# A change to a kernel

A Trainium2 kernel in Tile for eight cores. Each change is traced through the code before it is run; then its result is given, and at the end why.

## The inputs

From the reference program:

~~~python
D_MODEL = 2048
BATCH = 1
SEQ = 256
DEPTH = 1
HEAD_DIM = 128
MIX_WIDTH = D_MODEL
N_HEADS_TOTAL = MIX_WIDTH // HEAD_DIM
N_HEADS_SB = N_HEADS_TOTAL // 2
N_HEADS_DIL = N_HEADS_TOTAL - N_HEADS_SB
SB_WIDTH = N_HEADS_SB * HEAD_DIM
DIL_WIDTH = N_HEADS_DIL * HEAD_DIM
IN_WIDTH = 3 * (SB_WIDTH + DIL_WIDTH)
IN_SPLITS = (SB_WIDTH, 2 * SB_WIDTH, 3 * SB_WIDTH, 3 * SB_WIDTH + DIL_WIDTH, 3 * SB_WIDTH + 2 * DIL_WIDTH)
D_FF = -(-8 * D_MODEL // (3 * 256)) * 256
PLI_DIM = 256
BLOCK = 128
DIL_GROUPS = ((128, 1), (512, 4), (2048, 16))
NUM_BUCKETS = 32
MAX_DISTANCE = 2048
RMS_EPS = 1e-6
kernel_name = "hybrid_stickbreak_dilated_sandwich_trunk"
_first_inputs = setup_float32
_narrow_inputs = setup_float32
~~~

The reference program's inputs, by name, type and shape, before any split over the cores:

~~~text
x: bfloat16 [1, 256, 2048]
p: bfloat16 [1, 1, 256, 256]
ln_mix_pre: bfloat16 [1, 2048]
w_in: bfloat16 [1, 2048, 6144]
ln_head: bfloat16 [1, 2048]
w_out: bfloat16 [1, 2048, 2048]
ln_mix_post: bfloat16 [1, 2048]
rel_bias: bfloat16 [32, 8]
ln_ffn_pre: bfloat16 [1, 2048]
w_gate_up: bfloat16 [1, 2048, 11264]
w_down: bfloat16 [1, 5632, 2048]
ln_ffn_post: bfloat16 [1, 2048]
ln_pli: bfloat16 [1, 2048]
w_pli_gate: bfloat16 [1, 2048, 2048]
w_pli_proj: bfloat16 [1, 256, 2048]
~~~

## The kernel

This version passes the check below. Parts that the changes do not touch are left out, as marked.

~~~python
import math
import ml_dtypes
import numpy as np
import concourse.bass as bass
from concourse import mybir
BF = mybir.dt.bfloat16
F16 = mybir.dt.float16
F32 = mybir.dt.float32
ACT = mybir.ActivationFunctionType
ALU = mybir.AluOpType
AX = mybir.AxisListType
ENG = mybir.EngineType
CORES = ("core_a", "core_b", "hbm")
GROUPS = [list(range(8))]
P = 128
KT = 16
EPS = 1e-6
NEG = -1.0e30
HS = 2.0 ** -5
ZS = 1.0 / math.sqrt(128.0)
OUTSTANDING = 3
def input_shard_spec():
    return {
        "w_in": (None, None, "hbm"),
        "ln_head": (None, "hbm"),
        "w_out": (None, "hbm", None),
        "rel_bias": (None, ("core_a", "core_b")),
        "w_down": (None, CORES, None),
        "w_pli_gate": (None, None, CORES),
        "w_pli_proj": (None, None, CORES),
    }
def _bucket(d):
    if d < 16:
        return d
    v = 16 + int(np.float32(np.log(np.float32(d) / np.float32(16))) / np.float32(math.log(2048 / 16)) * np.float32(16))
    return min(v, 31)
def _tables():
    onehot = np.zeros((2, 32, 383), np.float32)
    lnc = np.full((2, 2, 383), NEG, np.float32)
    for j in range(383):
        d = j - 127
        if d > 0:
            lnc[0, :, j] = 0.0
        if d < 0:
            continue
        c = int(d <= 128) + int(d % 4 == 0) + int(d % 16 == 0)
        onehot[1, _bucket(d), j] = 1.0
        if c:
            lnc[1, :, j] = math.log(c)
    i = np.arange(P)
    ident = np.eye(P, dtype=np.float32)
    flip = (i[:, None] + i[None, :] == P - 1).astype(np.float32)
    tri = -(i[:, None] >= i[None, :]).astype(np.float32)
    f32 = np.zeros((2, P, 385), np.float32)
    f32[:, :, 0:P] = flip
    f32[0, :, P:2 * P] = tri
    f32[0, :, 2 * P:3 * P] = -1.0
    f32[0, :, 384] = EPS
    bf = np.zeros((2, P, P), np.float32)
    bf[1] = ident
    h16 = np.zeros((2, P, P), np.float32)
    h16[1] = math.sqrt(EPS)
    return (onehot.astype(ml_dtypes.bfloat16), lnc, f32, bf.astype(ml_dtypes.bfloat16), h16.astype(np.float16),
            ident.astype(ml_dtypes.bfloat16))
def kernel(tc, ins, outs):
    nc = tc.nc
# ... lines 67 to 74 left out
    order = tc.manual_schedule(engines={ENG.PE, ENG.Activation, ENG.DVE, ENG.Pool, ENG.SP})
    with (
# ... lines 77 to 82 left out
        tc.tile_pool(name="dr", bufs=1, space=bass.MemoryType.DRAM) as dp,
    ):
        def pair(shape, dt, nm):
            return [ap.tile(shape, dt, name=f"{nm}{h}") for h in range(2)]
# ... lines 87 to 101 left out
        with tc.collective(replica_groups=GROUPS, shared_outs=shared, sems=15) as cc, order:
            sems = iter(cc.sems)
            def allgather(dst, src, pat):
                s = next(sems)
                inc = cc.remote_dma_broadcast_einops(dst[:], src[:], remote_sem=s, repeat=pat)
                cc.wait_inc(s, inc, acquire=[dst[:]])
            def alltoall(dst, src):
                s = next(sems)
                inc = cc.remote_dma_broadcast_einops(
                    dst[:].rearrange("p r k t -> p r (k t)"), src[:].rearrange("p r k t -> p r (k t)"),
                    remote_sem=s, rearrange="R p S f -> S p R f")
                cc.wait_inc(s, inc, acquire=[dst[:]])
# ... lines 114 to 125 left out
            def after(d, e, why):
                tc.add_manual_dep(
                    d.ins, e.ins.name,
                    mybir.DependencyInfo(mybir.DependencyClass.Sync, mybir.DependencyReason.DATA), reason=why)
            def load(o, i, gate=None):
                d = nc.sync.dma_start(out=o, in_=i)
                if gate is not None:
                    after(d, gate, "bulk load behind a send")
                if len(bulk) >= OUTSTANDING:
                    after(d, bulk[-OUTSTANDING], "bulk loads leave room for exchanges")
                bulk.append(d)
            x = ins["x"]
            xt = [ep.tile([P, 2048], BF, name=f"xt{b}") for b in range(2)]
            cid = cp.tile([P, P], BF, name="cid")
            grow = cp.tile([P, P], BF, name="grow")
            nc.gpsimd.memset(grow[:], 0.0)
            relb = cp.tile([32, 2], BF, name="relb")
            onehot = cp.tile([32, 383], BF, name="onehot")
            lnc = cp.tile([2, 383], F32, name="lnc")
            nc.scalar.dma_start(out=cid[:], in_=id_d[:, :])
            for b in range(2):
                load(xt[b][:], x[0, b * P:(b + 1) * P, :])
            identb = cid[:]
            gains = ["ln_mix_pre", "ln_mix_post", "ln_ffn_pre", "ln_ffn_post", "ln_pli"]
            nc.scalar.dma_start(out=grow[0:16, :], in_=ins[gains[0]][0].rearrange("(k p) -> k p", p=P))
            nc.scalar.dma_start(out=relb[:], in_=ins["rel_bias"][:, :])
            nc.sync.dma_start(out=onehot[:], in_=onehot_d[bass.ds(par, 1), :, :].rearrange("a p n -> (a p) n"))
            nc.sync.dma_start(out=lnc[:], in_=lnc_d[bass.ds(par, 1), :, :].rearrange("a p n -> (a p) n"))
            cbf = cp.tile([P, P], BF, name="cbf")
            identd = cbf[:]
            cf32 = cp.tile([P, 385], F32, name="cf32")
            nc.gpsimd.dma_start(out=cf32[:], in_=f32_d[bass.ds(par_g, 1), :, :].rearrange("a p n -> (a p) n"))
            for i, g in enumerate(gains):
                if i:
                    nc.gpsimd.dma_start(out=grow[16 * i:16 * i + 16, :], in_=ins[g][0].rearrange("(k p) -> k p", p=P))
            lnh = ins["ln_head"][0].rearrange("(c p) -> c p", p=P)
            nc.gpsimd.dma_start(out=grow[80:82, :], in_=lnh[bass.ds(grp_g * 2, 2), :])
            flip = cf32[:, 0:P]
            tri = cf32[:, P:2 * P]
            negones = cf32[:, 2 * P:3 * P]
            epsh = cf32[:, 384:385]
            nc.gpsimd.dma_start(out=cbf[:], in_=bf_d[bass.ds(par_g, 1), :, :].rearrange("a p n -> (a p) n"))
            ones_s = cp.tile([P, P], F16, name="ones_s")
            nc.gpsimd.dma_start(out=ones_s[:], in_=h16_d[bass.ds(par_g, 1), :, :].rearrange("a p n -> (a p) n"))
            ones_1 = cp.tile([P, P], BF, name="ones_1")
            nc.vector.memset(ones_1[:], 1.0)
            ones_h = cp.tile([P, P], BF, name="ones_h")
            nc.vector.memset(ones_h[:], 1.0 / 128)
            ones_d = cp.tile([P, P], BF, name="ones_d")
            nc.vector.memset(ones_d[:], 1.0 / 2048)
            epst = cp.tile([P, 1], F32, name="epst")
            nc.vector.memset(epst[:], EPS)
            lnhs = cp.tile([P, 1], F32, name="lnhs")
            nc.vector.memset(lnhs[:], math.log(HS))
            nc.scalar.preload_act_table_set("natural_log_exp_and_others")
            w_in = ins["w_in"][0].rearrange("(k p) n -> p k n", p=P)
            win = []
            for s in range(3):
                t = ep.tile([P, KT, 256], BF, name=f"win{s}")
                for k in range(2):
                    load(t[:, 8 * k:8 * k + 8, :], w_in[:, 8 * k:8 * k + 8, bass.ds(grp * 256 + s * 1024, 256)])
                win.append(t)
            wout = []
            for s in range(2):
                t = wp.tile([P, 2048], BF, name=f"wout{s}")
                load(t[:], ins["w_out"][0, bass.ds(grp * 256 + s * P, P), :])
                wout.append(t)
            wgu = ins["w_gate_up"][0].rearrange("(k p) n -> p k n", p=P)
            gu_w = []
            for j, n in enumerate((256, 448)):
                gu_w.append((wp.tile([P, KT, n], BF, name=f"wg{j}"), wp.tile([P, KT, n], BF, name=f"wu{j}")))
            def load_gu(j, i, gate=None):
                c0, n, nch = ((0, 256, 2), (256, 448, 4))[j]
                t = gu_w[j][i]
                st = KT // nch
                for k in range(nch):
                    load(t[:, st * k:st * k + st, :],
                         wgu[:, st * k:st * k + st, bass.ds(pid * 704 + 5632 * i + c0, n)], gate=gate if k == 0 else None)
            load_gu(0, 0)
            load_gu(0, 1)
            def small(shape, dt=F32):
                return psm.tile(shape, dt, name="sm")
            def big(shape, dt=F32):
                return pb.tile(shape, dt, name="big")
            def rsqrt(dst, src, scale=1.0, bias=0.0, eps=None):
                nc.scalar.activation(out=dst, in_=src, func=ACT.Ln, scale=scale, bias=epst[:] if eps is None else eps)
                nc.scalar.activation(out=dst, in_=dst, func=ACT.Exp, scale=-0.5, bias=bias)
            def bck(a, n):
                return a.unsqueeze(2).to_broadcast([P, a.shape[1], n])
            ssx = cp.tile([P, 2, 4], F32, name="ssx")
            rx = cp.tile([P, 2], F32, name="rx")
            dg = [cp.tile([P, 2, P], BF, name=f"dg{b}") for b in range(2)]
            hT = ep.tile([P, KT, 256], F16, name="hT")
            gT = cp.tile([P, P], F32, name="gT")
            gT0 = cp.tile([P, 16], F32, name="gT0")
            def gain(i):
                return gT[:, 16 * i:16 * i + 16]
            def keep_warm(n):
                ps = big([P, P])
                for i in range(n):
                    nc.tensor.matmul(ps[:], lhsT=ones_1[:], rhs=ones_1[:], start=True, stop=True)
            keep_warm(60)
            junk = [ys[b][:].rearrange("p r k t -> p (r k t)") for b in range(2)]
            nc.scalar.activation(out=junk[0][:, 0:1024], in_=xt[0][:, 0:1024], func=ACT.Square, accum_out=ssx[:, 0, 0:1])
            nc.vector.scalar_tensor_tensor(out=junk[0][:, 1024:2048], in0=xt[0][:, 1024:2048], scalar=1.0,
                                           in1=xt[0][:, 1024:2048], op0=ALU.mult, op1=ALU.mult,
                                           accum_out=ssx[:, 0, 1:2])
            nc.vector.tensor_tensor(out=ssx[:, 0, 2:3], in0=ssx[:, 0, 0:1], in1=ssx[:, 0, 1:2], op=ALU.add)
            rsqrt(rx[:, 0:1], ssx[:, 0, 2:3], scale=1.0 / 2048, bias=lnhs[:])
            nc.scalar.activation(out=junk[1], in_=xt[1][:], func=ACT.Square, accum_out=ssx[:, 1, 2:3])
            rsqrt(rx[:, 1:2], ssx[:, 1, 2:3], scale=1.0 / 2048, bias=lnhs[:])
            gps = small([P, 16], BF)
            nc.tensor.transpose(gps[:], grow[0:16, :], cid[0:16, 0:16])
            nc.vector.tensor_copy(out=gT0[:], in_=gps[:])
            bv = cp.tile([2, 383], F32, name="bv")
            bvd = dp.tile([2, 512], F32, name="bvd")
            hank = cp.tile([P, 2, 256], F32, name="hank")
            def diag(b):
                nc.vector.tensor_scalar(out=dg[b][:, 0], in0=identb, scalar1=rx[:, b:b + 1], scalar2=None, op0=ALU.mult)
                nc.vector.scalar_tensor_tensor(out=dg[b][:, 1], in0=identb, scalar=rx[:, b:b + 1], in1=dg[b][:, 0],
                                               op0=ALU.mult, op1=ALU.subtract)
            def transpose_x(b, j):
                ps = big([P, 4, P])
                for k in range(4):
                    kt = 4 * j + k
                    for i in range(2):
                        nc.tensor.matmul(ps[:, k, :], lhsT=xt[b][:, kt * P:(kt + 1) * P], rhs=dg[b][:, i],
                                         start=(i == 0), stop=(i == 1))
                if j != 1:
                    nc.vector.tensor_tensor(out=hT[:, 4 * j:4 * j + 4, b * P:(b + 1) * P], in0=ps[:],
                                            in1=bck(gT0[:, 4 * j:4 * j + 4], P), op=ALU.mult)
                else:
                    for k in range(4):
                        kt = 4 * j + k
                        nc.scalar.activation(out=hT[:, kt, b * P:(b + 1) * P], in_=ps[:, k, :], func=ACT.Copy,
                                             scale=gT0[:, kt:kt + 1])
            diag(0)
            transpose_x(0, 0)
            transpose_x(0, 1)
            diag(1)
            transpose_x(0, 2)
            bv_ps = small([2, 383])
            nc.tensor.matmul(bv_ps[:], lhsT=relb[:], rhs=onehot[:], start=True, stop=True)
            nc.vector.tensor_tensor(out=bv[:], in0=bv_ps[:], in1=lnc[:], op=ALU.add)
            nc.gpsimd.dma_start(out=bvd[:, 0:383], in_=bv[:])
            bsrc = bvd[0:2, 0:256]
            nc.gpsimd.dma_start(out=hank[:], in_=bass.AP(tensor=bsrc.tensor, offset=bsrc.offset,
                                                         ap=[[1, P], [512, 2], [1, 256]]))
            transpose_x(0, 3)
            for j in range(4):
                transpose_x(1, j)
            xo = ep.tile([32, 2048], BF, name="xo")
            for h in range(2):
                nc.gpsimd.dma_start(out=xo[16 * h:16 * h + 16, :], in_=x[0, bass.ds(pid_g * 16 + h * P, 16), :])
            pt = ep.tile([P, 2, 256], BF, name="pt")
            nc.gpsimd.dma_start(out=pt[:], in_=ins["p"][0, 0].rearrange("(b p) n -> p b n", p=P))
            wpp = wp.tile([P, 2, 256], BF, name="wpp")
            nc.gpsimd.dma_start(out=wpp[:], in_=ins["w_pli_proj"][0].rearrange("(k p) n -> p k n", p=P))
            qkT = [ap.tile([P, 2, 256], F16, name=f"qk{s}") for s in range(2)]
            vt = ap.tile([P, 2, 256], F16, name="vt")
            def proj_qk(s, h, c):
                ps = big([P, P])
                for kt in range(KT):
                    nc.tensor.matmul(ps[:], lhsT=win[s][:, kt, c * P:(c + 1) * P], rhs=hT[:, kt, h * P:(h + 1) * P],
                                     start=(kt == 0), stop=(kt == KT - 1))
                nc.scalar.activation(out=qkT[s][:, c, h * P:(h + 1) * P], in_=ps[:], func=ACT.Copy,
                                     scale=(ZS / HS if s == 0 else 1.0 / HS))
            def proj_v(h):
                ps = big([P, 256])
                for kt in range(KT):
                    nc.tensor.matmul(ps[:], lhsT=hT[:, kt, h * P:(h + 1) * P], rhs=win[2][:, kt, :],
                                     start=(kt == 0), stop=(kt == KT - 1))
                nc.vector.tensor_scalar(out=vt[:, h], in0=ps[:], scalar1=1.0 / HS, scalar2=None, op0=ALU.mult)
            tT = cp.tile([P, 2, 2, 256], BF, name="tT")
            def bias_table():
                tb = small([P, 2, 256])
                nc.tensor.matmul(tb[:], lhsT=flip, rhs=hank[:], start=True, stop=True)
                nc.vector.tensor_copy(out=tT[:, 0], in_=tb[:])
                nc.vector.tensor_tensor(out=tT[:, 1], in0=tb[:], in1=tT[:, 0], op=ALU.subtract)
            st = {}
            def att_z(h):
                nb = h + 1
                z = pz.tile([P, 2, nb, P], F32, name="z")
                first = True
                for c in range(2):
                    q = qkT[0][:, c, h * P:(h + 1) * P]
                    for kb in range(nb):
                        off = (h - kb) * P
                        nc.tensor.matmul(z[:, c, kb], lhsT=qkT[1][:, c, kb * P:(kb + 1) * P], rhs=q, start=first,
                                         stop=False, skip_group_check=True)
                        first = False
                        for i in range(2):
                            nc.tensor.matmul(z[:, c, kb], lhsT=identb, rhs=tT[:, i, c, off:off + P], start=False,
                                             stop=(i == 1 and kb == nb - 1 and c == 1), skip_group_check=True)
                zq = pz.tile([P, 2, nb, P], F32, name="z")
                first = True
                for c in range(2):
                    nc.tensor.matmul(zq[:, c], lhsT=qkT[0][:, c, h * P:(h + 1) * P], rhs=qkT[1][:, c, 0:nb * P],
                                     start=first, stop=False, skip_group_check=True)
                    first = False
                    for kb in range(nb):
                        off = (h - kb) * P
                        for i in range(2):
                            nc.tensor.matmul(zq[:, c, kb], lhsT=tT[:, i, c, off:off + P], rhs=identb, start=False,
                                             stop=(i == 1 and kb == nb - 1 and c == 1), skip_group_check=True)
                az = tp.tile([P, 2, 2, P], F32, name="az")[:, :, 0:nb]
                nc.scalar.activation(out=az, in_=z[:], func=ACT.Abs)
                nc.scalar.activation(out=az, in_=az, func=ACT.Exp, scale=-1.0)
                nc.scalar.activation(out=az, in_=az, func=ACT.Ln, bias=1.0)
                mx = tp.tile([P, 2], F32, name="mx")
                nc.vector.tensor_reduce(out=mx[:], in_=zq[:].rearrange("p c k t -> p c (k t)"), axis=AX.X, op=ALU.max,
                                        negate=True)
                dm = tp.tile([P, 2, P], BF, name="dm")
                for c in range(2):
                    nc.vector.tensor_scalar(out=dm[:, c], in0=identd, scalar1=mx[:, c:c + 1], scalar2=None,
                                            op0=ALU.mult)
                sp = tp.tile([P, 2, 2, P], F32, name="sp")[:, :, 0:nb]
                nc.vector.scalar_tensor_tensor(out=sp, in0=z[:], scalar=0.0, in1=az, op0=ALU.max, op1=ALU.add)
                st[h] = z, sp, dm
            def att_tri(h):
                z, sp, dm = st[h]
                nb = h + 1
                for c in range(2):
                    for kb in range(nb):
                        nc.tensor.matmul(z[:, c, kb], lhsT=ones_1[:], rhs=dm[:, c], start=False, stop=False,
                                         skip_group_check=True)
                for c in range(2):
                    for kb in range(nb):
                        nc.tensor.matmul(z[:, c, kb], lhsT=tri, rhs=sp[:, c, kb], start=False,
                                         stop=(kb == nb - 1 and c == 1), skip_group_check=True)
                    if nb == 2:
                        nc.tensor.matmul(z[:, c, 0], lhsT=negones, rhs=sp[:, c, 1], start=False, stop=(c == 1),
                                         skip_group_check=True)
                a = tp.tile([P, 2, 2, P], F16, name="asb")[:, :, 0:nb]
                nc.scalar.activation(out=a, in_=z[:], func=ACT.Exp)
                st[h] = a
            def att_pv(h):
                a = st[h]
                nb = h + 1
                o_ps = small([P, 2, 2, P])
                for c in range(2):
                    for kb in range(nb):
                        nc.tensor.matmul(o_ps[:, 0, c], lhsT=vt[:, kb, c * P:(c + 1) * P], rhs=a[:, c, kb],
                                         start=(kb == 0), stop=(kb == nb - 1))
                for kb in range(nb):
                    nc.tensor.matmul(o_ps[:, 1], lhsT=ones_s[:], rhs=a[:, :, kb], start=(kb == 0), stop=(kb == nb - 1))
                sq = tp.tile([P, 2, 2, P], BF, name="hsq")
                nc.scalar.activation(out=sq[:], in_=o_ps[:], func=ACT.Square)
                st[h] = o_ps, sq
            oT = [ap.tile([P, 2, P], BF, name=f"oT{h}") for h in range(2)]
            def att_norm(h):
                o_ps, sq = st[h]
                ms = small([P, 2, P])
                for i in range(2):
                    nc.tensor.matmul(ms[:], lhsT=ones_h[:], rhs=sq[:, i], start=(i == 0), stop=(i == 1))
                r = tp.tile([P, 2, P], F32, name="hr_")
                rsqrt(r[:], ms[:], eps=epsh)
                for c in range(2):
                    nc.vector.scalar_tensor_tensor(out=oT[h][:, c], in0=o_ps[:, 0, c], scalar=gT[:, 80 + c:81 + c],
                                                   in1=r[:, c], op0=ALU.mult, op1=ALU.mult)
            def out_proj(h):
                for j in range(4):
                    ps = big([P, 4, P])
                    for k in range(4):
                        kt = 4 * j + k
                        for s in range(2):
                            nc.tensor.matmul(ps[:, k, :], lhsT=wout[s][:, kt * P:(kt + 1) * P], rhs=oT[h][:, s],
                                             start=(s == 0), stop=(s == 1))
                    dst = ys[h][:, :, 4 * j:4 * j + 4, :].rearrange("p r k t -> p k r t")
                    src = ps[:].rearrange("p k (r t) -> p k r t", r=8)
                    if j % 2:
                        nc.scalar.copy(out=dst, in_=src)
                    else:
                        nc.vector.tensor_copy(out=dst, in_=src)
                alltoall(yr[h], ys[h])
                sent["y", h] = cc.last_trigger
            sent = {}
            x2 = [ap.tile([P, KT, 16], F32, name=f"x2_{h}") for h in range(2)]
            xoT = ap.tile([P, 2, KT, 16], F32, name="xoT")
            gg = cp.tile([P, KT], F32, name="gg")
            xg = ap.tile([P, 2, KT, 16], F32, name="xg")
            def gains_t():
                gps = small([P, P], BF)
                nc.tensor.transpose(gps[:], grow[:], identb)
                nc.vector.tensor_copy(out=gT[:], in_=gps[:])
            def residual():
                nc.vector.tensor_tensor(out=gg[:], in0=gain(1), in1=gain(2), op=ALU.mult)
                xo_ps = small([P, KT, 32], BF)
                for kt in range(KT):
                    nc.tensor.transpose(xo_ps[:, kt, :], xo[:, kt * P:(kt + 1) * P], cid[0:32, 0:32])
                nc.vector.tensor_copy(out=xoT[:].rearrange("p h k t -> p k h t"),
                                      in_=xo_ps[:].rearrange("p k (h t) -> p k h t", h=2))
                for h in range(2):
                    nc.gpsimd.tensor_tensor(out=xg[:, h], in0=xoT[:, h], in1=bck(gain(2), 16), op=ALU.mult)
            hp = ap.tile([P, 2, 256], F32, name="hp")
            def pli_proj():
                p_ps = small([P, 2, 2, P], BF)
                for b in range(2):
                    for k in range(2):
                        nc.tensor.transpose(p_ps[:, k, b, :], pt[:, b, k * P:(k + 1) * P], identb)
                pT_ = ap.tile([P, 2, 2, P], BF, name="pT")
                nc.vector.tensor_copy(out=pT_[:], in_=p_ps[:])
                for c in range(2):
                    ps = small([P, 256])
                    for k in range(2):
                        nc.tensor.matmul(ps[:], lhsT=wpp[:, k, c * P:(c + 1) * P],
                                         rhs=pT_[:, k].rearrange("p b t -> p (b t)"), start=(k == 0), stop=(k == 1))
                    nc.vector.tensor_copy(out=hp[:, c], in_=ps[:])
            def bcr(r):
                return r.unsqueeze(1).to_broadcast([P, KT, 16])
            def stat(src):
                sq = cpool_t([P, KT, 16], BF, "csq")
                nc.scalar.activation(out=sq[:], in_=src, func=ACT.Square)
                ms = small([P, 16])
                for kt in range(KT):
                    nc.tensor.matmul(ms[:], lhsT=ones_d[:], rhs=sq[:, kt, :], start=(kt == 0), stop=(kt == KT - 1))
                return ms
            ctp = tc.sbuf_pool(name="ct", bufs=2)
            ctp_ = ctp.__enter__()
            def cpool_t(shape, dt, nm):
                return ctp_.tile(shape, dt, name=nm)
            def fold(rv):
                ps = pz.tile([P, KT, 16], F32, name="z")
                for r_ in range(8):
                    nc.tensor.matmul(ps[:], lhsT=identb, rhs=rv[:, r_], start=(r_ == 0), stop=(r_ == 7))
                return ps
            def chain1_a(h):
                ps = fold(yr[h])
                ms = stat(ps[:])
                yh = cpool_t([P, KT, 16], F32, "yh")
                nc.vector.tensor_tensor(out=yh[:], in0=ps[:], in1=bck(gg[:], 16), op=ALU.mult)
                yg = cpool_t([P, KT, 16], F32, "yg")
                nc.vector.tensor_tensor(out=yg[:], in0=ps[:], in1=bck(gain(1), 16), op=ALU.mult)
                r = cpool_t([P, 16], F32, "cr")
                rsqrt(r[:], ms[:])
                nc.vector.tensor_tensor(out=yh[:], in0=yh[:], in1=bcr(r[:]), op=ALU.mult)
                nc.vector.tensor_tensor(out=hs[h][:], in0=yh[:], in1=xg[:, h], op=ALU.add)
                allgather(hr[h], hs[h], "R p k t -> S p R k t")
                sent["h", h] = cc.last_trigger
                nc.vector.tensor_tensor(out=yg[:], in0=yg[:], in1=bcr(r[:]), op=ALU.mult)
                nc.vector.tensor_tensor(out=x2[h][:], in0=yg[:], in1=xoT[:, h], op=ALU.add)
            def chain1_b(h):
                ms = stat(x2[h][:])
                rsqrt(rs[h][:], ms[:])
                allgather(rr[h], rs[h], "R p t -> S p R t")
            def chain2(h):
                ps = fold(zr[h])
                ms = stat(ps[:])
                yg = cpool_t([P, KT, 16], F32, "yg")
                nc.vector.tensor_tensor(out=yg[:], in0=ps[:], in1=bck(gain(3), 16), op=ALU.mult)
                r = cpool_t([P, 16], F32, "cr")
                rsqrt(r[:], ms[:])
                nc.vector.tensor_tensor(out=yg[:], in0=yg[:], in1=bcr(r[:]), op=ALU.mult)
                nc.vector.tensor_tensor(out=us[h][:], in0=yg[:], in1=x2[h][:], op=ALU.add)
                allgather(ur[h], us[h], "R p k t -> S p R k t")
            def chain2_b(h):
                ms = stat(us[h][:])
                rsqrt(qs[h][:], ms[:])
                allgather(qr[h], qs[h], "R p t -> S p R t")
            for c in range(2):
                proj_qk(0, 0, c)
            for c in range(2):
                proj_qk(1, 0, c)
            bias_table()
            att_z(0)
            proj_v(0)
            att_tri(0)
            gains_t()
            proj_qk(0, 1, 0)
            att_pv(0)
            proj_qk(0, 1, 1)
            att_norm(0)
            proj_qk(1, 1, 0)
            residual()
            out_proj(0)
            load_gu(1, 0, sent["y", 0])
            proj_qk(1, 1, 1)
            att_z(1)
            chain1_a(0)
            load_gu(1, 1, sent["h", 0])
            proj_v(1)
            att_tri(1)
            chain1_b(0)
            pli_proj()
            fT = [ap.tile([P, 6, P], BF, name=f"fT{h}") for h in range(2)]
            def ffn_mix():
                nc.scalar.copy(out=wmx[:, :, 0:64], in_=gu_w[1][0][:, :, 384:448])
                nc.vector.tensor_copy(out=wmx[:, :, 64:128], in_=gu_w[1][1][:, :, 384:448])
            def up_tiles(j):
                tg, tu = gu_w[min(j, 1)]
                if j < 2:
                    return [(tg, 0), (tg, P), (tu, 0), (tu, P)]
                return [(tg, 256), (tu, 256), (wmx, 0)]
            up_ps = {}
            def ffn_up(h, j, tiles=None):
                if (h, j) not in up_ps:
                    up_ps[h, j] = big([P, 4, P])
                ps = up_ps[h, j]
                for i, (t, c0) in enumerate(up_tiles(j)):
                    if tiles is not None and i not in tiles:
                        continue
                    for kt in range(KT):
                        nc.tensor.matmul(ps[:, i, :], lhsT=t[:, kt, c0:c0 + P], rhs=hr[h][:, :, kt, :],
                                         start=(kt == 0), stop=(kt == KT - 1))
                return ps
            def ffn_act(h, j, ps):
                r2 = rr[h][:].rearrange("p r t -> p (r t)")
                def act(gv, uv, dst, n, np_, up0):
                    def r2b(p0):
                        return r2[p0:p0 + np_].unsqueeze(1).to_broadcast([np_, n, P])
                    g1 = tp.tile([P, 2, P], F32, name="g1")[0:np_, 0:n]
                    nc.vector.tensor_tensor(out=g1, in0=gv, in1=r2b(0), op=ALU.mult)
                    s1 = tp.tile([P, 2, P], F32, name="s1")[0:np_, 0:n]
                    nc.scalar.activation(out=s1, in_=g1, func=ACT.Exp, scale=-1.0)
                    u1 = tp.tile([P, 2, P], F32, name="u1")[0:np_, 0:n]
                    nc.vector.tensor_tensor(out=u1, in0=uv, in1=r2b(up0), op=ALU.mult)
                    nc.vector.tensor_tensor(out=u1, in0=u1, in1=g1, op=ALU.mult)
                    nc.scalar.activation(out=s1, in_=s1, func=ACT.Ln, bias=1.0)
                    nc.scalar.activation(out=s1, in_=s1, func=ACT.Exp, scale=-1.0)
                    nc.vector.tensor_tensor(out=dst, in0=s1, in1=u1, op=ALU.mult)
                if j < 2:
                    act(ps[:, 0:2], ps[:, 2:4], fT[h][:, 2 * j:2 * j + 2, :], 2, P, 0)
                else:
                    act(ps[:, 0:1], ps[:, 1:2], fT[h][:, 4:5, :], 1, P, 0)
                    act(ps[0:64, 2:3], ps[64:128, 2:3], fT[h][0:64, 5:6, :], 1, 64, 64)
# ... lines 551 to 566 left out
            def pli_gain(q):
                nc.vector.tensor_tensor(out=wpg[:, 4 * q:4 * q + 4, :], in0=wpg[:, 4 * q:4 * q + 4, :],
                                        in1=bck(gT[:, 64 + 4 * q:68 + 4 * q], 256), op=ALU.mult)
            def pli_mm(h, cs, t=None):
                if t is None:
                    xs = tp.tile([P, 2, 8, 16], BF, name="xs")
                    nc.gpsimd.tensor_copy(out=xs[:].rearrange("p k r t -> p r k t"),
                                          in_=ur[h][:, :, bass.ds(pid_g * 2, 2), :])
                    th = tp.tile([P, 2, P], F32, name="th")
                    o1 = tp.tile([P, 2, P], BF, name="o1")
                    t = xs, th, o1, {}
                for c in cs:
                    g_ps = t[3][c] = big([P, P])
                    for kt in range(KT):
                        nc.tensor.matmul(g_ps[:], lhsT=wpg[:, kt, c * P:(c + 1) * P], rhs=ur[h][:, :, kt, :],
                                         start=(kt == 0), stop=(kt == KT - 1))
                return t
            def pli_sig(h, t, c):
                xs, th, o1, g_ps = t
                thc = th[:, c]
                nc.vector.tensor_tensor(out=thc, in0=g_ps[c][:], in1=qr[h][:].rearrange("p r t -> p (r t)"),
                                        op=ALU.mult)
                nc.scalar.activation(out=thc, in_=thc, func=ACT.Exp, scale=-1.0)
                nc.scalar.activation(out=thc, in_=thc, func=ACT.Ln, bias=1.0)
                nc.scalar.activation(out=thc, in_=thc, func=ACT.Exp, scale=-1.0)
                nc.vector.tensor_tensor(out=o1[:, c], in0=hp[:, c, h * P:(h + 1) * P], in1=thc, op=ALU.mult)
            def pli_fin(h, t, cs, dst):
                xs, th, o1, _ = t
                o_ps = small([P, len(cs), P])
                for i, c in enumerate(cs):
                    nc.tensor.matmul(o_ps[:, i, :], lhsT=xs[:, c].rearrange("p r t -> p (r t)"), rhs=identb,
                                     start=True, stop=False)
                    nc.tensor.matmul(o_ps[:, i, :], lhsT=o1[:, c, :], rhs=identb, start=False, stop=True)
                lo, hi = cs[0] * P, (cs[-1] + 1) * P
                nc.vector.tensor_copy(out=os_[h][:, lo:hi], in_=o_ps[:].rearrange("p c t -> p (c t)"))
                s_ = next(sems)
                inc = cc.remote_dma_broadcast_einops(dst, os_[h][:, lo:hi], remote_sem=s_, repeat="R p c -> S p R c")
                cc.wait_inc(s_, inc, acquire=[dst])
            ffn_up(0, 0, [0])
            att_pv(1)
            ffn_up(0, 0, [1])
            att_norm(1)
            ffn_up(0, 0, [2, 3])
            out_proj(1)
            ctp.__exit__(None, None, None)
            tpool.__exit__(None, None, None)
            epool.__exit__(None, None, None)
            lpool = tc.sbuf_pool(name="l", bufs=1, reuse_waits="tile")
            lp = lpool.__enter__()
# ... lines 616 to 618 left out
            wd = lp.tile([P, 6, 2048], BF, name="wd")
            for h in range(2):
                nc.vector.memset(fT[h][64:128, 5, :], 0.0)
            nc.vector.memset(wd[64:128, 5, :], 0.0)
            wdn = ins["w_down"][0]
            for k in range(5):
                load(wd[:, k, :], wdn[k * P:(k + 1) * P, :])
            load(wd[0:64, 5, :], wdn[640:704, :])
            wpg = lp.tile([P, KT, 256], BF, name="wpg")
            wpgd = ins["w_pli_gate"][0].rearrange("(k p) n -> p k n", p=P)
            for k in range(2):
                load(wpg[:, 8 * k:8 * k + 8, :], wpgd[:, 8 * k:8 * k + 8, :])
            wmx = lp.tile([P, KT, P], BF, name="wmx")
            ffn_act(0, 0, up_ps[0, 0])
            ffn_mix()
            g = ffn_up(0, 1)
            ffn_act(0, 1, g)
            chain1_a(1)
            g = ffn_up(0, 2)
            chain1_b(1)
            ffn_act(0, 2, g)
            for j in range(2):
                g = ffn_up(1, j)
                ffn_act(1, j, g)
                pli_gain(2 * j)
                pli_gain(2 * j + 1)
            g = ffn_up(1, 2)
            ffn_act(1, 2, g)
            ffn_down(0, range(4))
            ffn_down(1, range(2))
            chain2(0)
            ffn_down(1, [2])
            chain2_b(0)
            ffn_down(1, [3])
            g0 = pli_mm(0, [0, 1])
            pli_sig(0, g0, 0)
            pli_sig(0, g0, 1)
            keep_warm(8)
            chain2(1)
            pli_fin(0, g0, [0, 1], orr[0][:])
            chain2_b(1)
            keep_warm(16)
            g1 = pli_mm(1, [0])
            pli_sig(1, g1, 0)
            pli_mm(1, [1], g1)
            pli_fin(1, g1, [0], orr[1][:, :, 0:P])
            pli_sig(1, g1, 1)
            pli_fin(1, g1, [1], orr[1][:, :, P:256])
            for h in range(2):
                nc.sync.dma_start(out=out[0, h * P:(h + 1) * P, :], in_=orr[h][:].rearrange("p r c -> p (r c)"))
            tpool.__exit__(None, None, None)
            lpool.__exit__(None, None, None)
~~~

## The check

Each version is built for the chip and then run in the instruction-level simulator with its race detector on. The run must end, and the outputs must be finite and agree with the reference within bounds. A version can fail by a data race, a semaphore race, a deadlock, NaN or inf, wrong values, a read of memory that it has not written, or a refusal by the build. The simulator fills memory that was never written with NaN and refuses most reads of bytes that still belong to an earlier tile. Tile gives a tile its slot at its first write; tiles of one tag take their slots in the order in which the code first writes them, while other ready work may be reordered; a deadlock over slots is found when the kernel is built. The race detector takes semaphore waits and drains, with what follows from them, as order. Queue order serves between TensorE's matmuls and transposes, except in the row-tile case below; on another engine it does not order a compute instruction's write after an earlier compute instruction's read, whatever the distance. It also counts as data races, when nothing orders them, two engines on one PSUM bank and 32-partition quadrant, reads included; two matmuls from different row tiles of one tiling mode into one bank and quadrant; and two Pool instructions in which different Q7 cores both read or both write the same 16 partitions, the cores being counted from each operand's start partition. A wait on an engine's compute instruction covers its earlier compute instructions. Most reads of SBUF or PSUM bytes last written under another tensor's name are refused, padding included.

## Change 1, to the kernel above

~~~diff
--- before.py
+++ after.py
@@ -49,15 +49,14 @@
             lnc[1, :, j] = math.log(c)
     i = np.arange(P)
     ident = np.eye(P, dtype=np.float32)
-    flip = (i[:, None] + i[None, :] == P - 1).astype(np.float32)
     tri = -(i[:, None] >= i[None, :]).astype(np.float32)
-    f32 = np.zeros((2, P, 385), np.float32)
-    f32[:, :, 0:P] = flip
-    f32[0, :, P:2 * P] = tri
-    f32[0, :, 2 * P:3 * P] = -1.0
-    f32[0, :, 384] = EPS
-    bf = np.zeros((2, P, P), np.float32)
-    bf[1] = ident
+    f32 = np.zeros((2, P, 257), np.float32)
+    f32[0, :, 0:P] = tri
+    f32[0, :, P:2 * P] = -1.0
+    f32[0, :, 256] = EPS
+    bf = np.zeros((2, P, 2 * P), np.float32)
+    bf[:, :, 0:P] = ident[::-1]
+    bf[1, :, P:] = ident
     h16 = np.zeros((2, P, P), np.float32)
     h16[1] = math.sqrt(EPS)
     return (onehot.astype(ml_dtypes.bfloat16), lnc, f32, bf.astype(ml_dtypes.bfloat16), h16.astype(np.float16),
@@ -143,27 +142,26 @@
             onehot = cp.tile([32, 383], BF, name="onehot")
             lnc = cp.tile([2, 383], F32, name="lnc")
             nc.scalar.dma_start(out=cid[:], in_=id_d[:, :])
-            for b in range(2):
-                load(xt[b][:], x[0, b * P:(b + 1) * P, :])
+            load(xt[0][:], x[0, 0:P, :])
             identb = cid[:]
             gains = ["ln_mix_pre", "ln_mix_post", "ln_ffn_pre", "ln_ffn_post", "ln_pli"]
+            nc.scalar.dma_start(out=relb[:], in_=ins["rel_bias"][:, :])
             nc.scalar.dma_start(out=grow[0:16, :], in_=ins[gains[0]][0].rearrange("(k p) -> k p", p=P))
-            nc.scalar.dma_start(out=relb[:], in_=ins["rel_bias"][:, :])
             nc.sync.dma_start(out=onehot[:], in_=onehot_d[bass.ds(par, 1), :, :].rearrange("a p n -> (a p) n"))
             nc.sync.dma_start(out=lnc[:], in_=lnc_d[bass.ds(par, 1), :, :].rearrange("a p n -> (a p) n"))
-            cbf = cp.tile([P, P], BF, name="cbf")
-            identd = cbf[:]
-            cf32 = cp.tile([P, 385], F32, name="cf32")
+            cbf = cp.tile([P, 2 * P], BF, name="cbf")
+            flip = cbf[:, 0:P]
+            identd = cbf[:, P:2 * P]
+            cf32 = cp.tile([P, 257], F32, name="cf32")
             nc.gpsimd.dma_start(out=cf32[:], in_=f32_d[bass.ds(par_g, 1), :, :].rearrange("a p n -> (a p) n"))
             for i, g in enumerate(gains):
                 if i:
                     nc.gpsimd.dma_start(out=grow[16 * i:16 * i + 16, :], in_=ins[g][0].rearrange("(k p) -> k p", p=P))
             lnh = ins["ln_head"][0].rearrange("(c p) -> c p", p=P)
             nc.gpsimd.dma_start(out=grow[80:82, :], in_=lnh[bass.ds(grp_g * 2, 2), :])
-            flip = cf32[:, 0:P]
-            tri = cf32[:, P:2 * P]
-            negones = cf32[:, 2 * P:3 * P]
-            epsh = cf32[:, 384:385]
+            tri = cf32[:, 0:P]
+            negones = cf32[:, P:2 * P]
+            epsh = cf32[:, 256:257]
             nc.gpsimd.dma_start(out=cbf[:], in_=bf_d[bass.ds(par_g, 1), :, :].rearrange("a p n -> (a p) n"))
             ones_s = cp.tile([P, P], F16, name="ones_s")
             nc.gpsimd.dma_start(out=ones_s[:], in_=h16_d[bass.ds(par_g, 1), :, :].rearrange("a p n -> (a p) n"))
@@ -185,6 +183,8 @@
                 for k in range(2):
                     load(t[:, 8 * k:8 * k + 8, :], w_in[:, 8 * k:8 * k + 8, bass.ds(grp * 256 + s * 1024, 256)])
                 win.append(t)
+                if s == 0:
+                    load(xt[1][:], x[0, P:2 * P, :])
             wout = []
             for s in range(2):
                 t = wp.tile([P, 2048], BF, name=f"wout{s}")
@@ -194,15 +194,16 @@
             gu_w = []
             for j, n in enumerate((256, 448)):
                 gu_w.append((wp.tile([P, KT, n], BF, name=f"wg{j}"), wp.tile([P, KT, n], BF, name=f"wu{j}")))
-            def load_gu(j, i, gate=None):
+            def load_gu(j, i, ks=range(4), gate=None):
                 c0, n, nch = ((0, 256, 2), (256, 448, 4))[j]
                 t = gu_w[j][i]
                 st = KT // nch
-                for k in range(nch):
-                    load(t[:, st * k:st * k + st, :],
-                         wgu[:, st * k:st * k + st, bass.ds(pid * 704 + 5632 * i + c0, n)], gate=gate if k == 0 else None)
+                for k in ks:
+                    if k < nch:
+                        load(t[:, st * k:st * k + st, :],
+                             wgu[:, st * k:st * k + st, bass.ds(pid * 704 + 5632 * i + c0, n)], gate=gate)
+                        gate = None
             load_gu(0, 0)
-            load_gu(0, 1)
             def small(shape, dt=F32):
                 return psm.tile(shape, dt, name="sm")
             def big(shape, dt=F32):
@@ -220,6 +221,10 @@
             gT0 = cp.tile([P, 16], F32, name="gT0")
             def gain(i):
                 return gT[:, 16 * i:16 * i + 16]
+            bv = cp.tile([2, 383], F32, name="bv")
+            bvs = cp.tile([2, 2, 383], BF, name="bvs")
+            bvd = dp.tile([2, 2, 512], BF, name="bvd")
+            tT = cp.tile([P, 2, 2, 256], BF, name="tT")
             def keep_warm(n):
                 ps = big([P, P])
                 for i in range(n):
@@ -232,14 +237,21 @@
                                            accum_out=ssx[:, 0, 1:2])
             nc.vector.tensor_tensor(out=ssx[:, 0, 2:3], in0=ssx[:, 0, 0:1], in1=ssx[:, 0, 1:2], op=ALU.add)
             rsqrt(rx[:, 0:1], ssx[:, 0, 2:3], scale=1.0 / 2048, bias=lnhs[:])
+            bv_ps = small([2, 383])
+            nc.tensor.matmul(bv_ps[:], lhsT=relb[:], rhs=onehot[:], start=True, stop=True)
+            nc.vector.tensor_tensor(out=bv[:], in0=bv_ps[:], in1=lnc[:], op=ALU.add)
+            nc.gpsimd.tensor_copy(out=bvs[:, 0], in_=bv[:])
+            nc.gpsimd.tensor_tensor(out=bvs[:, 1], in0=bv[:], in1=bvs[:, 0], op=ALU.subtract)
+            nc.gpsimd.dma_start(out=bvd[:, :, 0:383], in_=bvs[:])
+            bsrc = bvd[0:2, 0:2, 0:256]
+            for i in range(2):
+                nc.gpsimd.dma_start(out=tT[:, :, i], in_=bass.AP(tensor=bsrc.tensor, offset=bsrc.offset + 1024 * i,
+                                                                 ap=[[1, P], [512, 2], [1, 256]]))
             nc.scalar.activation(out=junk[1], in_=xt[1][:], func=ACT.Square, accum_out=ssx[:, 1, 2:3])
             rsqrt(rx[:, 1:2], ssx[:, 1, 2:3], scale=1.0 / 2048, bias=lnhs[:])
             gps = small([P, 16], BF)
             nc.tensor.transpose(gps[:], grow[0:16, :], cid[0:16, 0:16])
             nc.vector.tensor_copy(out=gT0[:], in_=gps[:])
-            bv = cp.tile([2, 383], F32, name="bv")
-            bvd = dp.tile([2, 512], F32, name="bvd")
-            hank = cp.tile([P, 2, 256], F32, name="hank")
             def diag(b):
                 nc.vector.tensor_scalar(out=dg[b][:, 0], in0=identb, scalar1=rx[:, b:b + 1], scalar2=None, op0=ALU.mult)
                 nc.vector.scalar_tensor_tensor(out=dg[b][:, 1], in0=identb, scalar=rx[:, b:b + 1], in1=dg[b][:, 0],
@@ -260,20 +272,9 @@
                         nc.scalar.activation(out=hT[:, kt, b * P:(b + 1) * P], in_=ps[:, k, :], func=ACT.Copy,
                                              scale=gT0[:, kt:kt + 1])
             diag(0)
-            transpose_x(0, 0)
-            transpose_x(0, 1)
+            for j in range(4):
+                transpose_x(0, j)
             diag(1)
-            transpose_x(0, 2)
-            bv_ps = small([2, 383])
-            nc.tensor.matmul(bv_ps[:], lhsT=relb[:], rhs=onehot[:], start=True, stop=True)
-            nc.vector.tensor_tensor(out=bv[:], in0=bv_ps[:], in1=lnc[:], op=ALU.add)
-            nc.gpsimd.dma_start(out=bvd[:, 0:383], in_=bv[:])
-            bsrc = bvd[0:2, 0:256]
-            nc.gpsimd.dma_start(out=hank[:], in_=bass.AP(tensor=bsrc.tensor, offset=bsrc.offset,
-                                                         ap=[[1, P], [512, 2], [1, 256]]))
-            transpose_x(0, 3)
-            for j in range(4):
-                transpose_x(1, j)
             xo = ep.tile([32, 2048], BF, name="xo")
             for h in range(2):
                 nc.gpsimd.dma_start(out=xo[16 * h:16 * h + 16, :], in_=x[0, bass.ds(pid_g * 16 + h * P, 16), :])
@@ -296,12 +297,6 @@
                     nc.tensor.matmul(ps[:], lhsT=hT[:, kt, h * P:(h + 1) * P], rhs=win[2][:, kt, :],
                                      start=(kt == 0), stop=(kt == KT - 1))
                 nc.vector.tensor_scalar(out=vt[:, h], in0=ps[:], scalar1=1.0 / HS, scalar2=None, op0=ALU.mult)
-            tT = cp.tile([P, 2, 2, 256], BF, name="tT")
-            def bias_table():
-                tb = small([P, 2, 256])
-                nc.tensor.matmul(tb[:], lhsT=flip, rhs=hank[:], start=True, stop=True)
-                nc.vector.tensor_copy(out=tT[:, 0], in_=tb[:])
-                nc.vector.tensor_tensor(out=tT[:, 1], in0=tb[:], in1=tT[:, 0], op=ALU.subtract)
             st = {}
             def att_z(h):
                 nb = h + 1
@@ -315,7 +310,7 @@
                                          stop=False, skip_group_check=True)
                         first = False
                         for i in range(2):
-                            nc.tensor.matmul(z[:, c, kb], lhsT=identb, rhs=tT[:, i, c, off:off + P], start=False,
+                            nc.tensor.matmul(z[:, c, kb], lhsT=flip, rhs=tT[:, i, c, off:off + P], start=False,
                                              stop=(i == 1 and kb == nb - 1 and c == 1), skip_group_check=True)
                 zq = pz.tile([P, 2, nb, P], F32, name="z")
                 first = True
@@ -326,7 +321,7 @@
                     for kb in range(nb):
                         off = (h - kb) * P
                         for i in range(2):
-                            nc.tensor.matmul(zq[:, c, kb], lhsT=tT[:, i, c, off:off + P], rhs=identb, start=False,
+                            nc.tensor.matmul(zq[:, c, kb], lhsT=tT[:, i, c, off:off + P], rhs=flip, start=False,
                                              stop=(i == 1 and kb == nb - 1 and c == 1), skip_group_check=True)
                 az = tp.tile([P, 2, 2, P], F32, name="az")[:, :, 0:nb]
                 nc.scalar.activation(out=az, in_=z[:], func=ACT.Abs)
@@ -342,20 +337,23 @@
                 sp = tp.tile([P, 2, 2, P], F32, name="sp")[:, :, 0:nb]
                 nc.vector.scalar_tensor_tensor(out=sp, in0=z[:], scalar=0.0, in1=az, op0=ALU.max, op1=ALU.add)
                 st[h] = z, sp, dm
-            def att_tri(h):
+            def att_tri(h, cs=(0, 1)):
                 z, sp, dm = st[h]
                 nb = h + 1
-                for c in range(2):
+                for c in cs:
                     for kb in range(nb):
                         nc.tensor.matmul(z[:, c, kb], lhsT=ones_1[:], rhs=dm[:, c], start=False, stop=False,
                                          skip_group_check=True)
-                for c in range(2):
+                for c in cs:
                     for kb in range(nb):
                         nc.tensor.matmul(z[:, c, kb], lhsT=tri, rhs=sp[:, c, kb], start=False,
                                          stop=(kb == nb - 1 and c == 1), skip_group_check=True)
                     if nb == 2:
                         nc.tensor.matmul(z[:, c, 0], lhsT=negones, rhs=sp[:, c, 1], start=False, stop=(c == 1),
                                          skip_group_check=True)
+            def att_exp(h):
+                z, sp, dm = st[h]
+                nb = h + 1
                 a = tp.tile([P, 2, 2, P], F16, name="asb")[:, :, 0:nb]
                 nc.scalar.activation(out=a, in_=z[:], func=ACT.Exp)
                 st[h] = a
@@ -449,13 +447,21 @@
                 for r_ in range(8):
                     nc.tensor.matmul(ps[:], lhsT=identb, rhs=rv[:, r_], start=(r_ == 0), stop=(r_ == 7))
                 return ps
-            def chain1_a(h):
+            ch = {}
+            def chain1_fold(h):
                 ps = fold(yr[h])
-                ms = stat(ps[:])
+                sq = cpool_t([P, KT, 16], BF, "csq")
+                nc.scalar.activation(out=sq[:], in_=ps[:], func=ACT.Square)
                 yh = cpool_t([P, KT, 16], F32, "yh")
                 nc.vector.tensor_tensor(out=yh[:], in0=ps[:], in1=bck(gg[:], 16), op=ALU.mult)
                 yg = cpool_t([P, KT, 16], F32, "yg")
                 nc.vector.tensor_tensor(out=yg[:], in0=ps[:], in1=bck(gain(1), 16), op=ALU.mult)
+                ch[h] = sq, yh, yg
+            def chain1_a(h):
+                sq, yh, yg = ch[h]
+                ms = small([P, 16])
+                for kt in range(KT):
+                    nc.tensor.matmul(ms[:], lhsT=ones_d[:], rhs=sq[:, kt, :], start=(kt == 0), stop=(kt == KT - 1))
                 r = cpool_t([P, 16], F32, "cr")
                 rsqrt(r[:], ms[:])
                 nc.vector.tensor_tensor(out=yh[:], in0=yh[:], in1=bcr(r[:]), op=ALU.mult)
@@ -486,27 +492,38 @@
                 proj_qk(0, 0, c)
             for c in range(2):
                 proj_qk(1, 0, c)
-            bias_table()
             att_z(0)
             proj_v(0)
             att_tri(0)
+            att_exp(0)
             gains_t()
+            transpose_x(1, 0)
+            transpose_x(1, 1)
+            att_pv(0)
+            transpose_x(1, 2)
+            transpose_x(1, 3)
+            att_norm(0)
             proj_qk(0, 1, 0)
-            att_pv(0)
-            proj_qk(0, 1, 1)
-            att_norm(0)
-            proj_qk(1, 1, 0)
             residual()
             out_proj(0)
-            load_gu(1, 0, sent["y", 0])
+            load_gu(0, 1, gate=sent["y", 0])
+            load_gu(1, 0, (0, 1))
+            proj_qk(0, 1, 1)
+            proj_qk(1, 1, 0)
             proj_qk(1, 1, 1)
             att_z(1)
+            chain1_fold(0)
+            proj_v(1)
             chain1_a(0)
-            load_gu(1, 1, sent["h", 0])
-            proj_v(1)
+            load_gu(1, 0, (2, 3), sent["h", 0])
+            load_gu(1, 1)
             att_tri(1)
+            att_exp(1)
             chain1_b(0)
             pli_proj()
+            att_pv(1)
+            att_norm(1)
+            out_proj(1)
             fT = [ap.tile([P, 6, P], BF, name=f"fT{h}") for h in range(2)]
             def ffn_mix():
                 nc.scalar.copy(out=wmx[:, :, 0:64], in_=gu_w[1][0][:, :, 384:448])
@@ -602,12 +619,6 @@
                 s_ = next(sems)
                 inc = cc.remote_dma_broadcast_einops(dst, os_[h][:, lo:hi], remote_sem=s_, repeat="R p c -> S p R c")
                 cc.wait_inc(s_, inc, acquire=[dst])
-            ffn_up(0, 0, [0])
-            att_pv(1)
-            ffn_up(0, 0, [1])
-            att_norm(1)
-            ffn_up(0, 0, [2, 3])
-            out_proj(1)
             ctp.__exit__(None, None, None)
             tpool.__exit__(None, None, None)
             epool.__exit__(None, None, None)
@@ -629,12 +640,15 @@
             for k in range(2):
                 load(wpg[:, 8 * k:8 * k + 8, :], wpgd[:, 8 * k:8 * k + 8, :])
             wmx = lp.tile([P, KT, P], BF, name="wmx")
+            ffn_up(0, 0)
             ffn_act(0, 0, up_ps[0, 0])
             ffn_mix()
             g = ffn_up(0, 1)
             ffn_act(0, 1, g)
+            chain1_fold(1)
+            ffn_up(0, 2, [0])
             chain1_a(1)
-            g = ffn_up(0, 2)
+            g = ffn_up(0, 2, [1, 2])
             chain1_b(1)
             ffn_act(0, 2, g)
             for j in range(2):
@@ -655,14 +669,14 @@
             pli_sig(0, g0, 1)
             keep_warm(8)
             chain2(1)
+            chain2_b(1)
             pli_fin(0, g0, [0, 1], orr[0][:])
-            chain2_b(1)
             keep_warm(16)
             g1 = pli_mm(1, [0])
+            pli_mm(1, [1], g1)
             pli_sig(1, g1, 0)
-            pli_mm(1, [1], g1)
+            pli_sig(1, g1, 1)
             pli_fin(1, g1, [0], orr[1][:, :, 0:P])
-            pli_sig(1, g1, 1)
             pli_fin(1, g1, [1], orr[1][:, :, P:256])
             for h in range(2):
                 nc.sync.dma_start(out=out[0, h * P:(h + 1) * P, :], in_=orr[h][:].rearrange("p r c -> p (r c)"))
~~~

### Trace

1. The diff in order.
- `_tables`: `flip` leaves `f32` (385 to 257 columns) and enters `bf` (P to 2P columns).
- Early loads: `xt[0]` alone; `relb` before `grow`; `cbf`, `cf32` resliced.
- `load(xt[1])` follows win0's two loads.
- `load_gu` gains `ks`; `load_gu(0, 1)` leaves the prologue.
- `bv`, `bvs`, `bvd`, `tT` are declared early; `hank` goes.
- The bias block moves up, splits into two bf16 parts on Pool, and fills `tT` by two DMAs.
- `transpose_x(1, *)` moves behind `gains_t()`; `bias_table` is removed; `att_z` uses `flip`.
- `att_tri` loses its exp to `att_exp`.
- `chain1_a` is split into `chain1_fold` and `chain1_a`.
- The main sequence is reordered, with `att_pv(1)`, `att_norm(1)`, `out_proj(1)` earlier and `ffn_up(0, 0)` later.
- `ffn_up(0, 2)` is split; `chain2_b(1)` and the last `pli_` calls move.

2. Tables. `ident[::-1]` has row i equal to ident row 127-i, so its ones lie where i+j=127: the old `flip`. It is set for both parities. `bf[1, :, P:]` is ident and `bf[0, :, P:]` zero, so `identd = cbf[:, P:2 * P]` keeps its parity meaning. In `f32`, tri is 0:128, the minus ones 128:256, EPS column 256; the slices `cf32[:, 0:P]`, `cf32[:, P:2 * P]`, `cf32[:, 256:257]` match. The declarations of `f32_d` and `bf_d` are in lines left out, and nothing is guessed of them.

3. Bias values: does the `tT` index order survive? `bvs` is [2 heads, 2 parts, 383]; part 0 is the bf16 rounding of `bv`, part 1 the remainder. `bvd[:, :, 0:383]` has element strides 1024 per head, 512 per part. Loop trip i=0 reads offset 0, steps `[1, P], [512, 2], [1, 256]`: head 0, both parts, into `tT[:, :, 0]`. Trip i=1 starts at 1024: head 1 into `tT[:, :, 1]`. So `tT[:, part, head]`, which is what `tT[:, i, c, off:off + P]` expects. The shapes [128,2,256] agree on both sides.

4. Does that read reach unwritten DRAM? Within a row the largest column is 127+255=382, and 0..382 are written. The largest flat element is 1024+512+382=1918, below 2048. The read names `bsrc.tensor`, the same `bvd` tensor as the write, so Tile sees the read after write. No gap.

5. The flip algebra. Formerly tb[q,n]=hank[127-q,n] and z took identb.T @ tT. Now `tT[p,n]` is bv[p+n], and `lhsT=flip, rhs=tT` gives out[q,n]=tT[127-q,n], the same value. For `zq`, `lhsT=tT, rhs=flip` gives out[m,n]=tT[127-n,m], again the old tT[n,m]. A mask entry of -1e30 times a zero of flip is zero and finite. The remainder part of -1e30 is finite as well. Both operands are bf16. The former table was formed with the same two-part rounding, so the values agree.

6. Legality on Pool. `nc.gpsimd.tensor_copy(out=bvs[:, 0], in_=bv[:])` and the subtract touch SBUF only; the PSUM read of `bv_ps` stays on DVE. The Trainium skill's GPSIMD page says consecutive Pool instructions are no barrier between Q7 cores; here partitions 0 and 1 belong to core 0 in both, and Tile also records the dependence of the subtract on `bvs[:, 0]`. The DMAs into `tT` cover disjoint columns: 0-255 and 512-767, then 256-511 and 768-1023. Their source is bf16 and so is `tT`, so no cast is involved.

7. First writers. `flip` and `identd` come from the `cbf` DMA; `relb`, `onehot`, `lnc` are loaded before the `bv_ps` matmul. `xt[1]` is loaded after win0, and its readers (`junk[1]` Square, `transpose_x(1, *)`) come later in code. `diag(1)` writes `dg[1]` before `transpose_x(1, 0)`. `gT0` is written before `transpose_x(0, 0)`.

8. Could ACT block on `xt[1]` while SP waits on ACT? SP order is xt0, onehot, lnc, win0 (2), xt1, win1 and so on; none of the loads up to xt1 has a gate, and xt1's waits on the third load before it, xt0. None of the loads up to xt1 waits on ACT's compute, so Square of `xt[1]` ends.

9. `load_gu`. `load_gu(0, 0)`: nch=2, ks 0..3, trips 0 and 1 load 8 k-tiles each, 2 and 3 skip. `load_gu(0, 1, gate=sent["y", 0])` gates trip 0 only. `load_gu(1, 0, (0, 1))` loads k-tiles 0-7; `(2, 3)` loads 8-15, gated on `sent["h", 0]`; `load_gu(1, 1)` loads all four quarters. All 16 k-tiles of four tensors are written. Both `sent` entries exist by then. Does any send wait on a gated load? The y0 send needs `wout`, loaded earlier; the h0 send needs `yr[0]`, hence every core's y0 send. No cycle.

10. Moved attention work. Is half 1 of `hT` ready for its readers? `att_z(0)` and `proj_v(0)` read columns 0:128 only. `transpose_x(1, 0..3)` precede `proj_qk(0, 1, 0)`. All four `proj_qk(*, 1, *)` precede `att_z(1)`, and `proj_v(1)` precedes `att_pv(1)`. `att_exp` replaces `st[h]` with `a` before each `att_pv`. `gains_t` precedes `att_norm(0)`; `residual()` sets `gg` and `xg` before `chain1_fold(0)`.

11. PSUM slots; the buffer counts are in lines left out, so only live overlap can be compared. Tag z: z(1), zq(1), then fold(0), the old succession; zq(1) ends at the `mx` reduce, ahead on DVE of anything that waits for fold. fold(0)'s last readers are Square and the `yg` multiply, all within `chain1_fold`, so it is freed sooner than needed. Tag sm: bv_ps, gps, gains gps, o_ps(0), ms(0), xo_ps, ms, ms, p_ps, ps, ps, o_ps(1), ms(1). At most two overlap (o_ps with ms), as formerly. Tag big: transposes, projections and out_proj each have consumers issued right behind them; `up_ps[0, 2]` is opened at tile 0 and held over `chain1_a(1)`, which takes no big slot. At the end g1 holds two big tiles, as g0 already did.

12. SBUF slots. `csq`, `yh`, `yg` are one set per `chain1_fold`, and `chain1_a` consumes them before `chain1_b` takes the next `csq`. For h=1 `cpool_t` rests on pool lines left out, but the tags and their order match the former `chain1_a(1)`. Growth: `hank` 2048 bytes gone, `bvs` 1532 and `cbf` 256 added, `cf32` 512 less, so `cp` shrinks.

13. Pool closing. `att_pv(1)`, `att_norm(1)`, `out_proj(1)` still precede the `__exit__` calls. The late `ffn_up(0, 0)` reads `gu_w` from `wp` and `hr[0]`, not the closed `ep`. `wd`, `wpg`, `wmx` reuse space whose readers were all issued earlier, with tile waits.

14. Exchanges. Could a core wait on a peer that waits back? The order y0, h0, r0, y1, h1, r1 is kept on every core. `chain1_fold(1)` needs y1, sent before any FFN work. `chain2_b(1)` takes its semaphore before `pli_fin(0)`; each exchange draws its own from `cc.sems`, and the count is unchanged, so the swap only renumbers them alike on all cores.

15. Tail. `pli_mm(1, [1], g1)` adds c=1 to the dictionary before `pli_sig(1, g1, 1)`. Each `pli_sig` writes its own `th[:, c]` and `o1[:, c]`, and `pli_fin` follows both. `os_` column halves are disjoint.

16. Same-bank pairs: in `chain1_fold` ACT and DVE both read fold's bank, which Tile's bank tracking orders within one tensor. That closes the conflict.

17. Weighing: no fault was followed to a failure. The riskiest new access is the hand-built read of `bvd` into `tT`; the bound 382 against `bvd[:, :, 0:383]` and the head offset `1024 * i` close it. Residual doubt is over slots, whose counts are not printed. The forecast is that the version passes.

Verdict before the run: it passes the check (chance of passing: 84 in 100).

### Result

The version passed the check.

## Why change 1 passed

A near version was refused by the build:

~~~text
ValueError: I-294: neuron-cc cannot compile the DMA traced at kernel.py:286. Its source access pattern on bvd_220 is [[-1, 128], [512, 2], [1, 256]] ([step, count] in elements, after Bass reshaped it to match the other side), starting at element 127. Dim 0 has a step of -1, and only a later dim may step backwards through DRAM. Issue one DMA for each step of dim 0, or copy in forward order and reorder afterwards (a matmul with a flipped identity reverses the partitions of finite values).
~~~

From that version to this one:

~~~diff
--- before.py
+++ after.py
@@ -55,6 +55,7 @@
     f32[0, :, P:2 * P] = -1.0
     f32[0, :, 256] = EPS
-    bf = np.zeros((2, P, P), np.float32)
-    bf[1] = ident
+    bf = np.zeros((2, P, 2 * P), np.float32)
+    bf[:, :, 0:P] = ident[::-1]
+    bf[1, :, P:] = ident
     h16 = np.zeros((2, P, P), np.float32)
     h16[1] = math.sqrt(EPS)
@@ -149,6 +150,7 @@
             nc.sync.dma_start(out=onehot[:], in_=onehot_d[bass.ds(par, 1), :, :].rearrange("a p n -> (a p) n"))
             nc.sync.dma_start(out=lnc[:], in_=lnc_d[bass.ds(par, 1), :, :].rearrange("a p n -> (a p) n"))
-            cbf = cp.tile([P, P], BF, name="cbf")
-            identd = cbf[:]
+            cbf = cp.tile([P, 2 * P], BF, name="cbf")
+            flip = cbf[:, 0:P]
+            identd = cbf[:, P:2 * P]
             cf32 = cp.tile([P, 257], F32, name="cf32")
             nc.gpsimd.dma_start(out=cf32[:], in_=f32_d[bass.ds(par_g, 1), :, :].rearrange("a p n -> (a p) n"))
@@ -244,6 +246,6 @@
             bsrc = bvd[0:2, 0:2, 0:256]
             for i in range(2):
-                nc.gpsimd.dma_start(out=tT[:, :, i], in_=bass.AP(tensor=bsrc.tensor, offset=bsrc.offset + 127 + 1024 * i,
-                                                                 ap=[[-1, P], [512, 2], [1, 256]]))
+                nc.gpsimd.dma_start(out=tT[:, :, i], in_=bass.AP(tensor=bsrc.tensor, offset=bsrc.offset + 1024 * i,
+                                                                 ap=[[1, P], [512, 2], [1, 256]]))
             nc.scalar.activation(out=junk[1], in_=xt[1][:], func=ACT.Square, accum_out=ssx[:, 1, 2:3])
             rsqrt(rx[:, 1:2], ssx[:, 1, 2:3], scale=1.0 / 2048, bias=lnhs[:])
@@ -309,5 +311,5 @@
                         first = False
                         for i in range(2):
-                            nc.tensor.matmul(z[:, c, kb], lhsT=identb, rhs=tT[:, i, c, off:off + P], start=False,
+                            nc.tensor.matmul(z[:, c, kb], lhsT=flip, rhs=tT[:, i, c, off:off + P], start=False,
                                              stop=(i == 1 and kb == nb - 1 and c == 1), skip_group_check=True)
                 zq = pz.tile([P, 2, nb, P], F32, name="z")
@@ -320,5 +322,5 @@
                         off = (h - kb) * P
                         for i in range(2):
-                            nc.tensor.matmul(zq[:, c, kb], lhsT=tT[:, i, c, off:off + P], rhs=identb, start=False,
+                            nc.tensor.matmul(zq[:, c, kb], lhsT=tT[:, i, c, off:off + P], rhs=flip, start=False,
                                              stop=(i == 1 and kb == nb - 1 and c == 1), skip_group_check=True)
                 az = tp.tile([P, 2, 2, P], F32, name="az")[:, :, 0:nb]
~~~

The place that could most easily have broken is the Hankel read of `bvd` into `tT`. It must deliver a table that the attention matmuls can use without the removed `bias_table()`.

This version reads forward: `offset=bsrc.offset + 1024 * i` with `ap=[[1, P], [512, 2], [1, 256]]`. Partition p then holds bv[p+n], with columns 0 to 382, all written by `bvd[:, :, 0:383]`. The rows come out reversed, and the matmuls undo that: `lhsT=flip, rhs=tT[...]` gives row q the value bv[127-q+n], and `rhs=flip` does the same for `zq`. `bf[:, :, 0:P] = ident[::-1]` supplies `flip` for both parities, in bf16 like `tT`.

The near version put the reversal in the DMA itself: `offset + 127 + 1024 * i`, `[[-1, P], ...]`, with `identb` in the matmuls. The message names that pattern, `[[-1, 128], [512, 2], [1, 256]]` starting at element 127, and states the rule: dim 0 of a DRAM source may not step by -1; only a later dim may step backwards. The rule comes from the message. The message itself offers a flipped identity for finite values, and the mask here is a finite -1.0e30.

On a chip. No chip run of this version is shown, and a pass in the simulator leaves that open.

The trace in hindsight. The forecast was right. Steps 3 to 5 decided it: the forward pattern, its bound of 382, and the flip algebra on both `z` and `zq`. Step 11's claim "At most two overlap (o_ps with ms), as formerly." holds: in the former order `o_ps` for h=1 was live from `att_pv(1)` to `att_norm(1)` with only `ms` beside it, and `o_ps(0)` there overlapped just `ms(0)` too. Steps 11 and 12 rested on left-out pool lines and step 2 on left-out table declarations; the pass settles these for the build and simulator. The trace never asked whether a backward source step would be legal, since the code has none.

To carry over. When a reversed table is fetched from DRAM by a hand-built pattern, check that dim 0 of the source steps forward, and that any flip left to a matmul is applied at every use of the table on finite values.
